# A change to a kernel

A Trainium2 kernel in raw Bass. Each change is traced through the code before it is run; then its result is given, and at the end why.

## The inputs

From the reference program:

~~~python
D_MODEL = 1024
BATCH = 1
SEQ = 256
DEPTH = 2
GRID_W = 64
CTX_LEN = 256
HEAD_DIM = 64
N_HEADS_A = 8
N_KV_A = 2
N_HEADS_B = 8
N_HEADS_C = 8
N_KV_C = 2
MIX_WIDTH = HEAD_DIM * (N_HEADS_A + N_HEADS_B + N_HEADS_C)
Q_BLOCK = 128
NB_ROWS = 8
NB_COLS = 16
WINDOW = 128
ROPE_THETA = 10000.0
EPS = 1e-6
IN_SIZES = (
    N_HEADS_A * HEAD_DIM, N_KV_A * HEAD_DIM, N_KV_A * HEAD_DIM,
    N_HEADS_B * HEAD_DIM, N_HEADS_B * HEAD_DIM, N_HEADS_B * HEAD_DIM,
    N_HEADS_C * HEAD_DIM, N_KV_C * HEAD_DIM, N_KV_C * HEAD_DIM,
    MIX_WIDTH,
)
IN_WIDTH = sum(IN_SIZES)
NSA_HEADS = 8
NSA_KV_GROUPS = 2
NSA_REP = NSA_HEADS // NSA_KV_GROUPS
CMP_LEN = 32
CMP_STRIDE = 16
CMP_HIDDEN = 128
SEL_BLOCK = 64
SEL_TOPK = 16
WINDOW_2 = 512
MOBA_HEADS = 8
MOBA_BLOCK = 256
MOBA_TOPK = 3
D_FF = 2816
NEG = -1e30
TINY = 1e-30
FORCE_BONUS = 1e4
NSA_WIDTH = NSA_HEADS * HEAD_DIM
NSA_KV_WIDTH = NSA_KV_GROUPS * HEAD_DIM
MOBA_WIDTH = MOBA_HEADS * HEAD_DIM
def setup_inputs(seed=0):
    out = dict(first_inputs(seed))
    for name, value in second_inputs(seed + 1).items():
        if name != "x":
            out[name + "_2"] = value
    return out
def setup_inputs(seed=0):
    import zlib
    import numpy as np
    out = dict(_drawn_inputs(seed))
    spreads = {}
    factors = {'q_norm_a': 8.0,
     'k_norm_a': 8.0,
     'rpb_b': 8.0,
     'sink_c': 8.0,
     'ffn1_norm_2': 8.0,
     'mix_norm_2': 8.0,
     'cmpk_pos_2': 8.0,
     'cmpv_pos_2': 12.953,
     'ffn2_norm_2': 8.0,
     'final_norm_2': 31.999}
    for name, (base, spread) in spreads.items():
        noise = np.random.default_rng([zlib.crc32(name.encode()), seed]).standard_normal(out[name].shape)
        drawn = base * np.exp(spread * noise) if base else spread * noise
        out[name] = __import__('jax').numpy.asarray(drawn.astype(out[name].dtype))
    for name, factor in factors.items():
        out[name] = (out[name] * factor).astype(out[name].dtype)
    return out
~~~

## The kernel

This version passes the check below. Parts that the changes do not touch are left out, as marked.

~~~python
from contextlib import ExitStack
from dataclasses import asdict, dataclass
import numpy as np
import concourse.bass as bass
from concourse import mybir
F32 = mybir.dt.float32
F32R = mybir.dt.float32r
ACT = mybir.ActivationFunctionType
ALU = mybir.AluOpType
AX = mybir.AxisListType
P = 128
D = 1024
KT = D // P
T = 256
TT = T // P
HD = 64
# ... lines 17 to 19 left out
GRID_W = 64
NB_ROWS, NB_COLS = 8, 16
assert T // GRID_W <= NB_ROWS
LAYERS = 2
# ... lines 24 to 27 left out
PW = 256
# ... lines 29 to 44 left out
class Stage:
# ... lines 46 to 50 left out
    units: int = 0
# ... lines 52 to 60 left out
COUNTED = ("panels", "steps", "ticks", "units", "groups", "pairs", "turns", "norms", "xtiles", "merges", "cmps", "tiles")
# ... lines 62 to 65 left out
def block1_stages(l):
# ... lines 67 to 70 left out
        of = [token_tiles(m, j, ctx) for j in pairs_of(m)]
# ... lines 72 to 78 left out
    def attn(m):
        ada = ADA_IN[m][2] if ctx else 0
        return Stage("attn" + m, l, panels=ada, ticks=ada,
                     units=24 if ctx else 16, groups=12 if ctx else 8, pairs=8 if ctx else 4)
# ... lines 83 to 87 left out
def block2_stages():
    down = Stage("down1", 0, panels=DOWN_PANELS, steps=4, ticks=DOWN_PANELS + 3)
    return [Stage("up1", 0, panels=FT, steps=FT, ticks=FT), down,
# ... lines 91 to 97 left out
            Stage("attn", 0, panels=2 * D // PW, ticks=2 * D // PW, units=24, groups=12, pairs=8),
# ... lines 99 to 104 left out
    one = {}
    at = dict.fromkeys(COUNTED, 0)
# ... lines 107 to 114 left out
    two = {}
    start = dict(at)
    for s in block2_stages():
        s.at = dict(at)
        two[s.name] = s
# ... lines 120 to 125 left out
def tick_tables():
    of_panel, of_step = {}, {}
    for s in [*ONE.values(), *TWO.values()]:
        p, q, t = s.at["panels"], s.at["steps"], s.at["ticks"]
        if s.name.startswith("down"):
# ... lines 131 to 133 left out
            for i, e in enumerate(DOWN_STEP_ENDS):
                of_step[q + i] = t + ends.index(e) + 1
            assert len(ends) == s.ticks
            continue
# ... lines 138 to 161 left out
def turn_slots(m, nq):
    if m == "B":
        slots = [[], [], [], []]
    elif m == "C":
        slots = [[("q", 2), ("q", 3)], [("k", 0), ("k", 1)], [("q", 0), ("q", 1)], []]
        slots = slots if nq == 4 else [slots[2], slots[1], [], []]
    elif nq == 4:
# ... lines 169 to 186 left out
for _name, _n in (("ones", P), ("sel", 2), ("eps", 1), ("ident", P),
# ... lines 188 to 206 left out
def program(nc, ctx, xin, smallg, small1, small2, consts, rpb, weights, out):
    def sb(name, cols, dt=F32):
        return ctx.enter_context(nc.sbuf_tensor(name, [P, cols], dt))
    def sem(name):
        return ctx.enter_context(nc.semaphore(name))
# ... lines 212 to 246 left out
    psum = ctx.enter_context(nc.psum_tensor("bank", [P, 8 * 512], F32))
    banks = [psum[:, i * 512:(i + 1) * 512] for i in range(8)]
    def const(name, rows=slice(0, P)):
        a, b = CONST[name]
        return cst[rows, a:b]
    ident, ones, eps = const("ident"), const("ones"), const("eps")
# ... lines 253 to 282 left out
    scores, negmax, exped, normed = sem("scores"), sem("negmax"), sem("exped"), sem("probs_normed")
    probT, probT_out, pv = sem("probs_turned"), sem("probs_turned_out"), sem("values_added")
    omul, uhi, usplit = sem("heads_gated"), sem("u_hi_ready"), sem("u_split_ready")
# ... lines 286 to 295 left out
    inv_cols, scale_rows, inva_ready = sem("token_inverses"), sem("token_inverses_over_rows"), sem("latent_inverses_copied")
    pool_tile, q_roped = sem("latents_normed_by_gpsimd"), sem("queries_roped")
    folded, fold_out = sem("column_groups_added"), sem("added_groups_read")
    gate_last, gate_tanh, gate_last_out = sem("gate_last_quarter"), sem("gate_last_tanh"), sem("gate_last_quarter_out")
    x_weighted = sem("residual_weighted")
    x_done = sem("residual_done")
    last_inverse, last_weighed = sem("far_last_inverses_turned"), sem("far_last_gate_weighed")
    dve_chain, act_chain = sem("dve_chain"), sem("act_chain")
    stored = sem("stored")
    L = PER_LAYER
    grows = {
        loaded[0]: (0, 16), loaded[1]: (0, 16), gates_in: (16, 0), compress_in[0]: (16, 0), compress_in[1]: (48, 0),
        hi_ready: (2 * (L["panels"] - len(PLAIN)), 4), lo_ready: (2 * (L["panels"] - len(PLAIN)), 4),
        folded: (3, 0), fold_out: (3, 0),
        tick: (L["ticks"], 2), tile_done: (L["tiles"], 0), freed: (L["steps"], 2),
        sqa_ready: (4 * L["norms"], 0), acca_ready: (L["norms"], 0), std_ready: (L["norms"], 0), suma_done: (L["norms"], 0), pool_chain: (2 * (L["norms"] - 1), 0),
# ... lines 312 to 314 left out
        scores: (L["units"], 0), negmax: (L["units"], 0), exped: (L["units"], 0), normed: (L["units"], 0),
        probT: (L["groups"], 0), probT_out: (L["groups"], 0), pv: (L["groups"], 0),
        omul: (L["pairs"], 0), uhi: (L["pairs"], 0), usplit: (L["pairs"], 0), roped: (4, 0),
# ... lines 318 to 325 left out
    def now(s, n):
        if Place.layer is not None:
            n = n + Place.layer * grows[s][0]
        if Place.turn is not None and grows[s][1]:
            n = n + Place.turn * grows[s][1]
        return n
    class Chain:
        def __init__(self, s):
            self.s, self.n = s, 0
        def next(self):
            self.n += 1
            return now(self.s, self.n)
# ... lines 338 to 387 left out
    def step_main(s):
        return psum[:, 1024 * (s % 2):1024 * (s % 2) + 1024].rearrange("p (c t) -> p c t", c=2)[:, :, 0:T]
    def step_rest(s):
        return psum[:, 1024 * (s % 2):1024 * (s % 2) + 1024].rearrange("p (c t) -> p c t", c=2)[:, :, T:2 * T]
# ... lines 392 to 401 left out
    class Unit:
# ... lines 403 to 405 left out
        blocks: list
# ... lines 407 to 409 left out
    class Step:
        units: list
        copies: list
        adds: list
        pair: int
        first: bool
        last: bool
        deferred: list
        cmp: bool = False
# ... lines 419 to 426 left out
        one = bias[:, a:a + T]
# ... lines 428 to 431 left out
        one = bias[:, BIASES:BIASES + P]
# ... lines 433 to 435 left out
    def attention_plan(blk, mixer, with_ctx):
        steps, pairs = [], []
# ... lines 438 to 440 left out
        if blk == 1:
            gqa = mixer != "B"
            def context():
                for p in range(NPAIR):
                    idx = p // 2 if gqa else p
                    units, adds = [], []
                    for e in range(2):
                        h = 2 * p + e
                        keys = k_split(idx, e, 512, T, 2 * T)
                        units.append(Unit([(q_split(p, e, T + qt * P), keys, qt * T, T) for qt in range(TT)],
# ... lines 451 to 456 left out
                    steps.append(Step(units, [(0, 512)], adds, len(pairs), True, True, [(qt, qt * P) for qt in range(TT)]))
# ... lines 458 to 460 left out
            for p in range(NPAIR):
                idx = p // 2 if gqa else p
                for qt in range(TT):
                    units, adds = [], []
                    for e in range(2):
# ... lines 466 to 471 left out
                        units.append(Unit([(q_split(p, e, qt * P), k_split(idx, e, 512, 0, 512), 0, 512)],
# ... lines 473 to 478 left out
                    steps.append(Step(units, [(0, 512)], adds, len(pairs), qt == 0, qt == 1, [(0, qt * P)]))
# ... lines 480 to 483 left out
        for p in range(NPAIR):
            g = p // 2
            for qt in range(TT):
                w = (qt + 1) * P
                units, adds = [], []
                for e in range(2):
                    h = 2 * p + e
                    units.append(Unit([(q_split(p, e, qt * P), k_split(2 * k + g, e, T, 0, w), k * T, w) for k in range(2)],
# ... lines 492 to 500 left out
                steps.append(Step(units, copies, adds, len(pairs), qt == 0, qt == 1, [], cmp=qt == 0))
            pairs.append((p, 0))
        for p in range(NPAIR):
            units, adds = [], []
            for e in range(2):
                units.append(Unit([(q_split(p, e, T + qt * P), k_split(4 + p, e, T, 0, (qt + 1) * P), qt * T, (qt + 1) * P)
# ... lines 507 to 514 left out
            steps.append(Step(units, [(0, T), (T + P, P)], adds, len(pairs), True, True, [(qt, qt * P) for qt in range(TT)]))
# ... lines 516 to 525 left out
        _, _, heads, tiles = head_part(j, wctx)
# ... lines 527 to 533 left out
    def stat(u, field, n):
        a = (u % 8) * 8 + field
        return stats[:, a:a + n]
    def stat2(g, field, n):
        one = stat(2 * g, field, 1)
        return bass.AP(one.tensor, one.offset, [list(one.ap[0]), [8, 2], [1, n]])
# ... lines 540 to 546 stand in the diff
    def turn_bank(b):
        return banks[4 + b % 3]
    def probs(u):
        return work[:, (u % 4) * 512:(u % 4) * 512 + 512]
    def probsT(g):
        return tok[:, PT0 + (g % 2) * 1024:PT0 + (g % 2) * 1024 + 1024]
    def by_head(ap, c, n):
        return ap.rearrange("p (e q) -> p e q", e=2)[:, :, c:c + n]
# ... lines 555 to 574 left out
    def gate_of(blk, pair):
        i, c = pair
        return gates[:, i * 512 + c * T:i * 512 + c * T + T]
    def u_of(part, blk, pair):
        i, c = pair
# ... lines 580 to 584 left out
    def _(sp):
# ... lines 586 to 589 left out
        for n in range(ADA_FIRST):
# ... lines 591 to 594 left out
            for i, part in enumerate(parts):
# ... lines 596 to 608 left out
        for layer in range(LAYERS):
            Place.layer = layer
            first = layer * L["panels"]
            for i, n in enumerate(RAWS):
# ... lines 613 to 616 left out
                sp.dma_start(raw_of(m, 0, PAN), weights[first + m]).then_inc(landed(m)[0], 16)
                if m == cmp0:
                    sp.dma_start(gates[:, 1792:1792 + KT * 32], weights[first + NSA_G][:, 0:KT * 32]).then_inc(gates_in, 16)
                    sp.dma_start(tok[:, 3584:3584 + PAN], weights[first + kv0 + 1]).then_inc(compress_in[0], 16)
                if n == TWO["nsa_q"].at["panels"]:
                    for q0, q1 in ((0, 8), (8, 12), (12, 16)):
                        to = compress_weights(1, q0)
                        to = bass.AP(to.tensor, to.offset, [list(to.ap[0]), [1, (q1 - q0) * P]])
                        sp.dma_start(to, weights[first + kv0 + 3][:, q0 * P:q1 * P]).then_inc(compress_in[1], 16)
# ... lines 626 to 631 left out
    def _(pool):
# ... lines 633 to 640 left out
        chain = Chain(pool_chain)
# ... lines 642 to 689 left out
    def _(act):
        chain = Chain(act_chain)
        Place.layer = Place.turn = None
        def round_half(n, h):
# ... lines 694 to 701 left out
            act.activation(slot_hi(n, a, b), raw_of(n, a, b), ACT.Copy).then_inc(hi_ready, 1)
# ... lines 703 to 716 left out
        def modulate_first(k, n):
            st = ONE["ada", 0]
            def rows(j):
                begin(st.at["steps"] + j)
                r = ROWS0 + (j % 2) * PW
                act.activation(tok[:, r:r + PW], banks[5 + j % 2][:, 0:PW], ACT.Copy).then_inc(freed, 1)
            for t in range(KT // 2):
                rows(2 * t)
                rows(2 * t + 1)
                if t < 2:
                    round_half(n, t)
                for kt in (2 * t, 2 * t + 1):
                    for part, normed in ((0, lat_normed), (1, ctx_normed)):
                        act.wait_ge(normed, kt + 1)
# ... lines 731 to 734 left out
        def second_norm():
# ... lines 736 to 747 left out
            act.activation(inva, banks[5][:, 0:T], ACT.Copy).then_inc(inva_ready, 1)
# ... lines 749 to 764 left out
            act.activation(invb, banks[5][:, 0:T], ACT.Copy).then_inc(invb_ready, 1)
# ... lines 766 to 779 left out
        def attention(blk, mixer, with_ctx, st):
            steps, pairs = attention_plan(blk, mixer, with_ctx)
            g0, p0 = st.at["groups"], st.at["pairs"]
            late = late_gate(mixer, st.layer) if blk == 1 else 0
            sooner = 2 if blk == 1 and mixer == "A" and with_ctx else 0
            for i in range(len(steps) + 6):
                if late and i == 2:
                    act.wait_ge(gate_last, late)
                    w = 2 * T if with_ctx else T
                    act.activation(gates[:, 1536:1536 + w], late_bank(mixer, st.layer)[:, 0:w], ACT.Tanh, scale=0.5).then_inc(gate_tanh, 1)
                for r, slot in enumerate(ADA_SLOTS[mixer] if st.panels and blk == 1 else ()):
                    n, row = st.at["panels"] + r, ADA_ROW[mixer] + r
                    if i == slot + 1:
# ... lines 793 to 795 left out
                        act.activation(cmpw[:, 0:PW], banks[7][:, 0:PW], ACT.Copy).then_inc(row_out, 1)
                j = i - 2
                if 0 <= j < len(steps):
                    g = g0 + j
                    act.wait_ge(probT, now(probT, g + 1))
# ... lines 801 to 807 stand in the diff
                for r, slot in enumerate(ADA_SLOTS[mixer] if st.panels and blk == 1 else ()):
                    if 0 <= i + sooner - slot - 4 < 2:
                        round_half(st.at["panels"] + r + 2, i + sooner - slot - 4)
                if i < len(steps):
                    g = g0 + i
                    for e, un in enumerate(steps[i].units):
                        u = 2 * g + e
                        act.wait_ge(negmax, now(negmax, u + 1))
                        if e == 0 and g >= 2:
                            act.wait_ge(probT, now(probT, g - 1))
                        for k, (c, w, sink, _) in enumerate(un.segs):
# ... lines 819 to 821 left out
                            x = act.activation(probs(u)[:, c:c + w], score_bank(u, st)[:, c:c + w], ACT.Exp, bias=stat(u, k, 1),
                                               scale=1.0 if un.bias is None and un.added is None else -1.0, accum_out=stat(u, 2 + k, 1))
                        x.then_inc(exped, 1)
                for r, slot in enumerate(GATE_SLOTS if blk == 2 else ()):
# ... lines 826 to 828 left out
                if 0 <= j < len(steps) and steps[j].last:
                    pr = steps[j].pair
                    act.wait_ge(omul, now(omul, p0 + pr + 1))
                    act.activation(u_of(ahi, blk, pairs[pr]), gated(p0 + pr), ACT.Copy).then_inc(uhi, 1)
        def turns(b, top, bottom):
            act.wait_ge(turned, now(turned, b + 1))
            act.activation(*top, ACT.Copy)
            act.activation(*bottom, ACT.Copy).then_inc(turn_out, 1)
        def turns_hi(b, dst, scale=1.0):
            act.wait_ge(turned, now(turned, b + 1))
            act.activation(dst, tile4(turn_bank(b)[:, :], dst.shape[1]), ACT.Copy, scale=scale).then_inc(turn_hi, 1)
# ... lines 840 to 843 left out
        for l in range(LAYERS):
# ... lines 845 to 857 left out
            for m in MIX1:
                def qkv(m):
                    st = ONE["qkv" + m, l]
                    s, tiles = st.at["steps"] - 1, st.at["tiles"]
                    for j in range(st.panels):
                        n = st.at["panels"] + j
                        if j in pairs_of(m):
                            round_panel(n + 2)
                            continue
                        s += 1
                        if j - 1 in pairs_of(m):
                            sec = (Q1, K1, V1)[j // 2]
                            last = token_tiles(m, j - 1, wctx) - 1
                            act.wait_ge(freed, s)
                            if m == "B" and j < 4:
                                (hi, _), per, w, scale = near_tiles(j - 1, wctx)
                                for tt in range(last + 1):
                                    act.wait_ge(*((tile_done, tiles + tt + 1) if tt < last else (tick, PANEL_TICK[n])))
                                    act.activation(hi[:, tt * per:(tt + 1) * per, 0:w], tile4(step_banks(s)[tt % 2][:, :], per), ACT.Copy,
                                                   scale=scale).then_inc(near_hi, 1)
                                    if tt % 2:
                                        s += tt < last
                                tiles += last
                                round_panel(n + 2)
                                continue
                            for tt in range(last + 1):
                                act.wait_ge(*((tile_done, tiles + tt + 1) if tt < last else (tick, PANEL_TICK[n])))
                                e = act.activation(tok[:, sec + tt * 512:sec + (tt + 1) * 512], step_banks(s)[tt % 2][:, :], ACT.Copy)
                                if tt % 2:
                                    e.then_inc(freed, 1)
                                    s += tt < last
                            tiles += last
                            round_panel(n + 2)
                            continue
                        late = m == "A" and j == 2
# ... lines 893 to 899 left out
                        for c in range(2 if full else 1):
                            bk = step_banks(s)[c][:, :].rearrange("p (t w) -> p t w", t=2)
                            for a, w, (sec, col) in [(x[2], x[3], (x[0], x[1])) for x in kinds]:
                                dst = tok[:, sec:sec + 2048].rearrange("p (t w) -> p t w", t=4)[:, 2 * c:2 * c + 2, col:col + w]
                                e = act.activation(dst, bk[:, :, a:a + w], ACT.Copy)
# ... lines 905 to 914 left out
                        if late:
# ... lines 916 to 922 left out
                        if late and wctx:
# ... lines 924 to 946 left out
                def wout(m):
                    st = ONE["wout" + m, l]
                    for q in range(4):
                        if m == "C" and wctx:
# ... lines 951 to 957 left out
                            if q == 2:
                                continue
# ... lines 960 to 963 left out
                        elif q % 2:
# ... lines 965 to 1003 left out
        for layer in range(LAYERS):
# ... lines 1005 to 1008 left out
            def up(st, first_hidden):
                s0, n0 = st.at["steps"], st.at["panels"]
                with act.Fori(0, FT // 2) as turn:
# ... lines 1012 to 1014 left out
                    for j in range(2):
# ... lines 1016 to 1019 left out
                        act.activation(tile4(up_rest(j), 2), step_rest(s), ACT.Copy).then_inc(rest_out, 1)
# ... lines 1021 to 1026 left out
                        act.activation(dst, gu[:, T:2 * T], ACT.Copy).then_inc(hhi_ready, 1)
                    Place.turn = None
            def residual_rest(s, factor):
# ... lines 1030 to 1032 left out
                act.activation(tile4(work[:, 2048:2560], 2), step_rest(s), ACT.Copy, scale=factor).then_inc(rest2_out, 1)
            def down(st, next_weight):
                last = st.name == "down2" and layer == LAYERS - 1
                if last:
                    act.activation(warm[:, :], eps, ACT.Sqrt)
                for n in range(DOWN_PANELS):
                    if not last or n + 2 < DOWN_PANELS:
                        round_half(st.at["panels"] + n + 2, 0)
                    for j, e in enumerate(DOWN_STEP_ENDS):
                        if (e - 1) // NB == n:
                            if j < RESTS:
                                residual_rest(st.at["steps"] + j, 0.5)
                            if last:
                                continue
                            act.wait_ge(freed, now(freed, st.at["steps"] + j + 1))
                            norm_hi(next_weight, (2 * j, 2 * j + 1))
                    if not last or n + 2 < DOWN_PANELS:
# ... lines 1050 to 1056 left out
            q0, kv0, m0 = (TWO[x].at["panels"] for x in ("nsa_q", "nsa_kv", "moba_qkv"))
            round_panel(q0)
            begin(s)
            act.wait_ge(rcol_turned, now(rcol_turned, 1))
            act.activation(rcol[:, :], banks[7][:, T:T + 4:2], ACT.Copy).then_inc(rcol_ready, 1)
# ... lines 1062 to 1068 left out
            act.activation(gate_rows, step_banks(s)[0], ACT.Copy).then_inc(freed, 1)
            round_panel(q0 + 1)
            def tokens(name, c):
# ... lines 1072 to 1077 left out
                for tt in range(TT):
                    act.wait_ge(*((tick, now(tick, PANEL_TICK[n])) if tt else (tile_done, now(tile_done, st.at["tiles"] + c + 1))))
# ... lines 1080 to 1082 left out
                    elif name == "nsa_kv":
# ... lines 1084 to 1090 left out
            def compress_out(j):
                s = TWO["nsa_kv"].at["steps"] + 2 * j + 1
                begin(s)
                act.activation(compress_rows(j), step_banks(s)[0][:, 0:P], ACT.Copy).then_inc(freed, 1)
# ... lines 1095 to 1127 left out
            act.activation(kct[0:32, 0:HD], banks[7][0:32, 0:HD], ACT.Copy).then_inc(cm_act, 1)
# ... lines 1129 to 1140 left out
            act.activation(cmp_keys_part(0, 1), cmp_keys_from(1), ACT.Copy).then_inc(cm_act, 1)
# ... lines 1142 to 1152 left out
            act.activation(pcT, banks[7][:, 0:T], ACT.Copy).then_inc(cm_act, 1)
# ... lines 1154 to 1158 left out
            for j in range(4):
# ... lines 1160 to 1165 left out
                act.activation(ahi[:, H2 + 2048 + j * 512:H2 + 2048 + (j + 1) * 512],
                               work[:, (j % 2) * 1024 + 512:(j % 2) * 1024 + 1024], ACT.Copy).then_inc(mhi_ready, 1)
# ... lines 1168 to 1187 left out
    def _(dve):
# ... lines 1189 to 1207 left out
        def weighted_rope_tables():
            a = NSMALL1 + SMALL1["qn"][0]
            for to, name, first in zip(rope_q, ("cos1", "sin1", "nsin1"), (0, 0, HALF)):
                to, table = tile4(to, TT), tile4(const(name), TT)
# ... lines 1212 to 1215 left out
        def second_norm(k):
            st = ONE["wout" + MIX1[-1], 0]
            n = st.at["panels"] + 3
            def normed(kt):
# ... lines 1220 to 1277 left out
        def modulate_first(k, n):
# ... lines 1279 to 1291 left out
            for t in range(KT // 2):
                pair_modulation(t)
                for kt in (2 * t, 2 * t + 1):
                    for part, normed in ((0, lat_normed), (1, ctx_normed)):
                        a = kt * 2 + part
                        dve.scalar_tensor_tensor(x_first(kt)[:, part * T:(part + 1) * T], x_of(kt, part * T, (part + 1) * T),
                                                 moda[:, a:a + 1], inv[part], ALU.mult, ALU.mult).then_inc(normed, 1)
# ... lines 1299 to 1338 left out
        def attention(blk, mixer, with_ctx, st):
            steps, pairs = attention_plan(blk, mixer, with_ctx)
            g0, p0 = st.at["groups"], st.at["pairs"]
            late = late_gate(mixer, st.layer) if blk == 1 else 0
# ... lines 1343 to 1348 left out
            for i in range(len(steps) + 6):
# ... lines 1350 to 1356 left out
                if far_tail and j == len(steps) - 2:
                    y = gated(p0 + steps[j].pair)
                    dve.wait_ge(last_inverse, 1)
                    dve.wait_ge(usplit, p0 + steps[j].pair - 1)
                    dve.wait_ge(gate_last_out, late)
                    dve.scalar_tensor_tensor(y, out_bank[:, T:2 * T], 0.5, gate_of(1, pairs[-1]), ALU.mult,
                                             ALU.mult).then_inc(last_weighed, 1)
                if far_tail and j == len(steps) - 1:
                    dve.wait_ge(pv, now(pv, g0 + j + 1))
                    dve.wait_ge(last_weighed, 1)
                    dve.tensor_tensor(y, out_bank[:, 0:T], y, ALU.mult).then_inc(omul, 1)
                elif 0 <= j < len(steps) and steps[j].last:
                    pr = steps[j].pair
                    dve.wait_ge(pv, now(pv, g0 + j + 1))
                    if p0 + pr - 1 >= 1:
                        dve.wait_ge(usplit, now(usplit, p0 + pr - 1))
                    y = gated(p0 + pr)
                    if late and pairs[pr][0] == NPAIR - 1:
                        dve.wait_ge(gate_last_out, late)
# ... lines 1376 to 1384 left out
                    m.then_inc(omul, 1)
# ... lines 1386 to 1391 left out
                if 0 <= j < len(steps) and not steps[j].deferred:
                    for e, un in enumerate(steps[j].units):
# ... lines 1394 to 1404 left out
                        m.then_inc(normed, 1)
# ... lines 1406 to 1413 left out
                for e in range(2 if i < len(steps) else 0):
                    un, u = steps[i].units[e], 2 * (g0 + i) + e
# ... lines 1416 to 1448 left out
                if late and i == 2:
                    dve.wait_ge(gate_tanh, late)
                    w = 2 * T if with_ctx else T
                    g = gates[:, 1536:1536 + w]
                    dve.scalar_tensor_tensor(g, g, 1.0, late_bank(mixer, st.layer)[:, 0:w], ALU.add, ALU.mult).then_inc(gate_last_out, 1)
                j = i - 1
                if 0 <= j < len(steps) and steps[j].deferred:
                    g, un = g0 + j, steps[j].units[0]
# ... lines 1457 to 1465 left out
                    o.then_inc(normed, 2)
                j = i - 5
                if 0 <= j < len(steps) and steps[j].last:
                    pr = steps[j].pair
                    dve.wait_ge(uhi, now(uhi, p0 + pr + 1))
# ... lines 1471 to 1514 left out
        def rope(src, dst, heads, cos, sin, nsin, rows=P, dup=False):
# ... lines 1516 to 1535 left out
        for l in range(LAYERS):
# ... lines 1537 to 1621 left out
            def qkv(m):
                st = ONE["qkv" + m, l]
                for j in range(st.panels):
                    n = st.at["panels"] + j + 2
                    late = m == "A" and j == 2
# ... lines 1627 to 1663 left out
            def wout(m):
# ... lines 1665 to 1671 left out
                for q in range(4):
                    s = st.at["steps"] + q
                    if m == "C" and wctx:
                        if q >= 2:
                            dve.wait_ge(last_latents, q - 1)
                            residual_c(q, 0).then_inc(lat_done, 1)
                            continue
# ... lines 1679 to 1683 left out
                        continue
# ... lines 1685 to 1726 left out
        for layer in range(LAYERS):
# ... lines 1728 to 1764 left out
            def down(st, rests, k, weight):
                n = 0
                last = st.name == "down2" and layer == LAYERS - 1
                for j in range(4):
                    while (n + 1) * NB < DOWN_STEP_ENDS[j]:
                        if not last or n + 2 < DOWN_PANELS:
# ... lines 1771 to 1774 left out
                    if j and not last:
                        norm_lo(k, weight, j - 1)
                    if j and last:
# ... lines 1778 to 1786 left out
                if last:
# ... lines 1788 to 1795 left out
            def rotate(tt, what):
# ... lines 1797 to 1800 left out
                elif what == "nsa_k":
# ... lines 1802 to 1807 left out
            q0, kv0, m0 = (TWO[x].at["panels"] for x in ("nsa_q", "nsa_kv", "moba_qkv"))
            sq0, skv0, s0 = (TWO[x].at["steps"] for x in ("nsa_q", "nsa_kv", "moba_qkv"))
            split_panel(q0)
# ... lines 1811 to 1817 left out
            split_panel(q0 + 1)
# ... lines 1819 to 1839 left out
            rope(kct[0:32, 0:HD], kct[0:32, P:2 * P], 1, *[const(x)[0:32] for x in ("cosc", "sinc", "nsinc")], rows=32, dup=True)
# ... lines 1841 to 1881 left out
            g0 = tile4(gT[:, :], 2).rearrange("p q (h b) -> p q h b", b=3)[:, :, :, 0]
            dve.tensor_tensor(tile4(cstat[:, 0:16], 2), tile4(cstat[:, 0:16], 2), g0, ALU.mult).then_inc(dve_chain, 1)
# ... lines 1884 to 1895 left out
            for j in range(4):
# ... lines 1897 to 1901 left out
                for branch, m in enumerate((m1, m2)):
# ... lines 1903 to 1932 left out
        for j in range(3):
            dve.tensor_tensor(x_pair(j), x_pair(j), bcast(banks[5][:, 0:T], 1, 2), ALU.mult).then_inc(x_done, 1)
        for kt in (KT - 2, KT - 1):
            m = dve.scalar_tensor_tensor(x_of(kt), x_of(kt), smg[:, 8 + kt:9 + kt], banks[5][:, 0:T], ALU.mult, ALU.mult)
        m.then_inc(x_done, 1)
    @block.tensor
    def _(pe):
        Place.layer = Place.turn = None
        def mm3(dst, whi_, wlo_, xhi_, xlo_, start, stop):
            pe.matmul(dst, whi_, xhi_, start=start, stop=False, skip_group_check=True)
            pe.matmul(dst, whi_, xlo_, start=False, stop=False, skip_group_check=True)
            return pe.matmul(dst, wlo_, xhi_, start=False, stop=stop, skip_group_check=True)
        def mm2(bank, whi_, wlo_, xhi_, start, stop):
            pe.matmul(bank.rearrange("p (c t) -> p c t", c=2), whi_, with_rest(xhi_), start=start, stop=False, skip_group_check=True)
            return pe.matmul(bank[:, 0:T], wlo_, xhi_, start=False, stop=stop, skip_group_check=True)
        def need(n, half):
# ... lines 1949 to 1954 left out
        def feature_major(n, dst, m, rhs, blocks=range(NB), inputs=None, begins=True, ends=True):
            bl = list(blocks)
# ... lines 1957 to 1970 left out
        def feature_major_rest(n, bank, m, rhs, inputs=None, blocks=range(NB)):
            for b in blocks:
# ... lines 1973 to 1978 left out
        def token_major(n, dst, blk, tt, width=PW, inputs=None, tiles=range(KT), fresh=True):
# ... lines 1980 to 2005 left out
        def token_half(n, half, banks_of, blk, s, done=(), near=None):
            for quarter in range(2):
                for tt, bank in enumerate(banks_of):
                    if half + quarter == 0 and tt in done:
                        continue
# ... lines 2011 to 2028 left out
        def warming(n, bank=banks[5], source=work[:, 2048:2560]):
            for _ in range(n):
                pe.matmul(bank[:, 0:T], ones, source[:, 0:T], start=True, stop=True, skip_group_check=True)
        def to_columns(rows, dst):
            for e in range(2):
                o = pe.matmul(dst[:, 2 * e:2 * e + 2], rows[:, e * P:(e + 1) * P], const("sel"),
# ... lines 2035 to 2043 left out
        def token_sums(bank, squares, ready, steps, done=None):
# ... lines 2045 to 2052 left out
        def over_rows_of_tokens(bank, part):
            pe.wait_ge(inv_cols, part + 1)
            for tt in range(TT):
                one = cstat[:, 4 * part + 2 * tt:4 * part + 2 * tt + 1]
                col = bass.AP(one.tensor, one.offset, [list(one.ap[0]), [0, P]])
                o = pe.transpose(bank[:, tt * P:(tt + 1) * P], col, ident)
# ... lines 2059 to 2072 left out
        def turn(b, blocks):
            if b - 2 >= 1:
                pe.wait_ge(turn_out, now(turn_out, b - 2))
            for k, src in enumerate(blocks):
                o = pe.transpose(turn_bank(b)[:, k * P:(k + 1) * P], src, ident)
            o.then_inc(turned, 1)
        def attention(blk, mixer, with_ctx, st, ahead):
            steps, pairs = attention_plan(blk, mixer, with_ctx)
# ... lines 2081 to 2086 stand in the diff
                    if i < 2:
                        pe.wait_ge(freed, now(freed, st.at["steps"] - 1 + i))
                    if g >= 2:
                        pe.wait_ge(exped, now(exped, 2 * g - 2))
                    if blk == 1 and i == 4 and late_part(mixer, st.layer):
                        turned_all = ONE["turn" + mixer, st.layer]
                        pe.wait_ge(turn_out, turned_all.at["turns"] + turned_all.turns)
                    units = steps[i].units
                    masks = units[0].masks
                    for k in range(len(units[0].parts)):
                        for a, b in ((0, 0), (0, 1), (1, 0)):
                            for e in range(2):
                                q, keys, c, w = units[e].parts[k]
                                o = pe.matmul(score_bank(2 * g + e, st)[:, c:c + w], q[a], keys[b], start=k + a + b == 0, stop=a == 1,
                                              skip_group_check=True)
                                if a == 1 and k == len(units[0].parts) - 1 and not masks:
                                    o.then_inc(scores, 1)
                    for k, (c, n, pick, rows) in enumerate(masks):
                        for e in range(2):
                            o = pe.matmul(score_bank(2 * g + e, st)[:, c:c + n], rounded(e, pick, P), rounded(e, rows, n),
# ... lines 2107 to 2109 left out
                if late and i == 1:
                    last_gate(mixer, st.layer)
                j = i - 2
                if blk == 2 and j == 0:
                    pe.wait_ge(turn_out, now(turn_out, TWO["turn_moba"].at["turns"] + 2 * TT))
                if 0 <= j < len(steps):
# ... lines 2116 to 2129 stand in the diff
                for r, slot in enumerate(ADA_SLOTS[mixer] if st.panels and blk == 1 else ()):
                    row = ADA_ROW[mixer] + r
                    if i == slot + 2:
                        pe.wait_ge(row_out, row + 1)
                        c = MOD_COLS + 4 * row
                        to_columns(cmpw[:, 0:PW], banks[7][:, c:c + 4]).then_inc(row_turned, 1)
                j = i - 3
                if blk == 2 and i == len(steps) + 2:
# ... lines 2138 to 2153 stand in the diff
                        pe.matmul(out_bank[:, 0:T], vblk[:, pr * P:(pr + 1) * P], pcT, start=True, stop=False,
                                  skip_group_check=True)
                    for k, (e, v, c, n, q0, start) in enumerate(step.adds):
                        o = pe.matmul(out_bank[e * HD:(e + 1) * HD, q0:q0 + n], v, probsT(g)[:, c:c + n],
                                      start=start, stop=k >= len(step.adds) - 2, skip_group_check=True)
                    o.then_inc(pv, 1)
                if far_tail and j == len(steps) - 2:
                    g = g0 + len(steps) - 1
                    pe.wait_ge(normed, 2 * g + 2)
                    pe.transpose(out_bank[:, T + P:2 * T], inverse_rows(blk, g, 0), ident).then_inc(last_inverse, 1)
                if blk == 1 and i >= len(steps):
                    ahead(i - len(steps))
                for r, slot in enumerate(ADA_SLOTS[mixer] if st.panels and blk == 1 else ()):
# ... lines 2167 to 2185 left out
        for l in range(LAYERS):
# ... lines 2187 to 2223 left out
            def qkv(m):
                st = ONE["qkv" + m, l]
                s = st.at["steps"] - 1
                for j in range(st.panels):
                    n = st.at["panels"] + j
                    if j in pairs_of(m):
                        tiles = token_tiles(m, j, wctx)
                        pair = [step_banks(s + 1 + tt // 2)[tt % 2] for tt in range(tiles)]
                        near = near_tiles(j, wctx)[1:3] if m == "B" and j < 4 else None
                        token_half(n, 0, pair, 1, s + 1, done=(0, 1) if j == 0 else (), near=near)
                        token_half(n + 1, 1, pair, 1, s + 1, near=near)
                        s += tiles // 2
                        continue
                    if j - 1 in pairs_of(m):
                        continue
                    s += 1
                    if m == "A" and j == 0 and wctx:
                        continue
# ... lines 2242 to 2244 left out
                    if m == "A" and j == 0:
                        for kt in range(KT):
# ... lines 2247 to 2254 left out
                            for tt, d in enumerate(dst):
                                xh, xl = (act_x(x, 1, kt, tt * P, (tt + 1) * P) for x in (ahi, alo))
                                o = mm3(d, xh, xl, wh, wl, kt == 0 and tt % 2 == 0, kt == KT - 1)
                    else:
                        for tt, d in enumerate(dst):
# ... lines 2260 to 2263 left out
            def qkv_ahead(m, k):
# ... lines 2265 to 2267 left out
                for tt in tiles:
                    if tt == 0:
                        take(s)
                    if m == "B":
                        feature_quarter(st.at["panels"], 0, 0, step_banks(s)[tt], tt, *near_tiles(0, wctx)[1:3])
                        continue
# ... lines 2274 to 2280 left out
            def gate(m):
# ... lines 2282 to 2284 left out
                for j in range(2):
                    n, s = st.at["panels"] + j, st.at["steps"] + j
                    take(s)
                    for c in range(1 if j and late_gate(m, l) and not late_part(m, l) else 2):
                        split = j == 1 and (wctx or m == "A" and c == 1)
                        to = late_bank(m, l) if c and late_part(m, l) and j else step_banks(s)[c]
                        o = feature_major(n, to[:, 0:w], c,
# ... lines 2292 to 2298 left out
                        if slots[2 * j + c] and b == ONE["turn" + m, l].at["turns"]:
# ... lines 2300 to 2302 left out
                            if ONE["attn" + m, l].at["pairs"] >= 1:
                                pe.wait_ge(omul, now(omul, ONE["attn" + m, l].at["pairs"]))
# ... lines 2305 to 2309 left out
                        if split and late_part(m, l):
                            feature_major(n, to[:, 0:w], c,
                                          lambda b: (act_x(ahi, 1, b, 0, w), act_x(alo, 1, b, 0, w)),
                                          range(4, 6), begins=False, ends=False)
                        elif split:
                            feature_major(n, to[:, 0:w], c,
# ... lines 2316 to 2324 left out
            def wout_tile(kt, halves, done=()):
                st, at = ONE["woutC", l], ONE["attnC", l]
                for c in halves:
                    if c in done:
                        continue
# ... lines 2330 to 2369 left out
            def wout(m):
# ... lines 2371 to 2377 left out
                for j in range(2):
                    n = st.at["panels"] + j
                    for c in range(2):
                        if m == "C" and j == 0:
                            continue
                        s = st.at["steps"] + 2 * j + c
                        take(s)
                        if m == "C" and wctx and j == 1:
                            if c == 0:
                                wout_last_tiles(n)
                            continue
# ... lines 2389 to 2412 left out
        for layer in range(LAYERS):
# ... lines 2414 to 2417 left out
            def up_turn(st, k, sums):
                for j in range(2):
                    n, s = st.at["panels"] + j, st.at["steps"] + j
                    take(s)
                    late = sums is norm_both
                    turn = 4 if late else 6
                    for blocks in (range(0, turn), range(turn, NB)) if j == 0 else (range(NB),):
                        for c in range(2):
                            o = feature_major_rest(n, step_banks(s)[c], c, lambda b: act_x(ahi, 2, b, 0, T),
                                                   inputs=(x_split, 8 * k, 1) if j == 0 and c == 0 else None, blocks=blocks)
                            if sums is not None and j == 0 and (c, blocks[0]) == ((1, turn) if late else (0 if sums is norm_last else 1, 0)):
# ... lines 2429 to 2460 left out
            def tok_panels(name, width=PW, which=None):
                st = TWO[name]
                for j in range(st.panels) if which is None else (which,):
                    n, s = st.at["panels"] + j, st.at["steps"] + j
                    take(s)
                    first = name == "cmp_kv"
# ... lines 2467 to 2543 left out
            pe.transpose(banks[7][:, 0:P], kct[:, P:2 * P], ident).then_inc(cm_pe, 1)
# ... lines 2545 to 2616 left out
def columns(w, c0, width=PW):
    k = w.shape[0] // P
    return w[:, c0:c0 + width].reshape(k, P, width).transpose(1, 0, 2).reshape(P, k * width)
def weight_stream(a):
# ... lines 2621 to 2629 left out
    def pair(w, c0):
# ... lines 2631 to 2633 left out
    at = {"A": (0, hb, 0), "B": (768, 1280, 1), "C": (2304, 2816, 2)}
# ... lines 2635 to 2671 left out
    for l in range(LAYERS):
        w_in = a["w_in_2"][l]
        def ffn(which):
# ... lines 2675 to 2678 left out
            blocks = np.concatenate([columns(wd, m * PW) for m in range(D // PW)], 1)
# ... lines 2680 to 2711 left out
    def put(name, v, rows=P):
# ... lines 2713 to 2751 left out
def bias_tiles(rpb):
    t = np.arange(T)
    row, col = t // GRID_W, t % GRID_W
    dr = row[None, :] - row[:, None] + NB_ROWS - 1
    dc = np.clip(col[None, :] - col[:, None] + NB_COLS - 1, 0, 2 * NB_COLS - 2)
    tiles = rpb.reshape(LAYERS * NH, 2 * NB_ROWS - 1, 2 * NB_COLS - 1)[:, dr, dc]
    first = np.clip(col - NB_COLS // 2, 0, GRID_W - NB_COLS)
    tiles = np.where((col[None, :] >= first[:, None]) & (col[None, :] < first[:, None] + NB_COLS), tiles, NEG)
    tiles = tiles.reshape(LAYERS * NPAIR, 2, TT, P, T).transpose(0, 2, 3, 1, 4)
    return tiles.reshape(LAYERS * NPAIR * TT, P, 2 * T)
def small_tiles(a):
    s1 = np.zeros((P, LAYERS, NSMALL1), np.float32)
    s2 = np.zeros((P, LAYERS, NSMALL2), np.float32)
    for l in range(LAYERS):
# ... lines 2766 to 2772 left out
        for k, x in enumerate(("cmpk_pos_2", "cmpv_pos_2")):
            p0 = SMALL2["pos"][0] + 16 * k
# ... lines 2775 to 2783 left out
    both = np.concatenate([a["x"][0].T.reshape(KT, P, T), a["ctx"][0].T.reshape(KT, P, T)], 2)
# ... lines 2785 to 2795 left out
~~~

## The check

Each version is built for the chip and then run in the instruction-level simulator with its race detector on. The run must end, and the outputs must be finite and agree with the reference within bounds. A version can fail by a data race, a semaphore race, a deadlock, NaN or inf, wrong values, a read of memory that it has not written, or a refusal by the build. The simulator fills memory that was never written with NaN and refuses most reads of bytes that still belong to an earlier tile.

## Change 1, to the kernel above

~~~diff
--- before.py
+++ after.py
@@ -540,7 +540,14 @@
     def inverse_rows(blk, g, k):
         a = (K1, M2 + 1536)[blk - 1] + (g % 4) * 2 * P + k * P
         return tok[:, a:a + P]
-    prob_banks = psum[:, 4 * 512:6 * 512]
+    def prob_half(h, c):
+        return banks[4 + h][:, c // 2:c // 2 + HD]
+    def turned_from(c, n):
+        x = psum[:, 4 * 512:6 * 512].rearrange("p (h e x) -> p h e x", h=2, e=2)[:, :, :, c // 2:(c + n) // 2]
+        return x.rearrange("p h e (b q) -> p h e b q", q=HD)
+    def turned_to(g, c, n):
+        x = probsT(g).rearrange("p (e x) -> p e x", e=2)[:, :, c:c + n]
+        return x.rearrange("p e (b h q) -> p h e b q", h=2, q=HD)
     out_bank = banks[6]
     def late_bank(m, l):
         return banks[7 if late_part(m, l) else 6]
@@ -801,7 +808,13 @@
                     if g >= 2:
                         act.wait_ge(pv, now(pv, g - 1))
                     for c, n in steps[j].copies:
-                        o = act.activation(by_head(probsT(g), c, n), by_head(prob_banks, c, n), ACT.Copy)
+                        to, turned_in = turned_to(g, c, n), turned_from(c, n)
+                        if n == 512:
+                            o = act.activation(to.rearrange("p h e b q -> p h (e b) q"),
+                                               turned_in.rearrange("p h e b q -> p h (e b) q"), ACT.Copy)
+                            continue
+                        for b in range(n // P):
+                            o = act.activation(to[:, :, :, b, :], turned_in[:, :, :, b, :], ACT.Copy)
                     o.then_inc(probT_out, 1)
                 if blk == 1 and 3 <= i + sooner < 5:
                     round_half(ONE["gate" + mixer, st.layer].at["panels"] + 3, i + sooner - 3)
@@ -2081,6 +2094,22 @@
             g0, p0 = st.at["groups"], st.at["pairs"]
             late = late_gate(mixer, st.layer) if blk == 1 else 0
             far_tail = blk == 1 and mixer == "C" and not with_ctx
+            def turn_probs(g, e, c, d, h):
+                rows = slice(h * HD, (h + 1) * HD)
+                return pe.transpose(prob_half(h, e * 512 + d), probs(2 * g + e)[rows, c:c + P], ident[rows, h * HD:(h + 1) * HD])
+            def out_bank_free(j):
+                if late and j == 0:
+                    pe.wait_ge(gate_last_out, late)
+                if steps[j].first and p0 + steps[j].pair >= 1:
+                    pe.wait_ge(omul, now(omul, p0 + steps[j].pair))
+                if steps[j].deferred:
+                    pe.wait_ge(normed, now(normed, 2 * (g0 + j) + 2))
+            def spread(j, k, h):
+                rows, q0 = slice(h * HD, (h + 1) * HD), T + steps[j].deferred[k][1] + h * HD
+                pe.transpose(out_bank[:, q0:q0 + HD], inverse_rows(blk, g0 + j, k)[rows], ident[rows, h * HD:(h + 1) * HD])
+            def whole_spread(j, k):
+                q0 = T + steps[j].deferred[k][1]
+                pe.transpose(out_bank[:, q0:q0 + P], inverse_rows(blk, g0 + j, k), ident)
             for i in range(len(steps) + 3):
                 if i < len(steps):
                     g = g0 + i
@@ -2116,14 +2145,30 @@
                     g = g0 + j
                     if g >= 1:
                         pe.wait_ge(probT_out, now(probT_out, g))
+                    between = i >= 3 and bool(steps[i - 3].deferred)
+                    held = len(steps[i - 3].deferred) if between else 0
                     for e, un in enumerate(steps[j].units):
                         if steps[j].deferred:
                             pe.wait_ge(exped, now(exped, 2 * g + e + 1))
                         else:
                             pe.wait_ge(normed, now(normed, 2 * g + e + 1))
-                        for c, d in un.blocks:
-                            o = pe.transpose(prob_banks[:, e * 512 + d:e * 512 + d + P], probs(2 * g + e)[:, c:c + P], ident)
-                    o.then_inc(probT, 1)
+                        for k, (c, d) in enumerate(un.blocks):
+                            last = k - len(un.blocks) + held if e else -1
+                            if last < 0:
+                                o = turn_probs(g, e, c, d, 0)
+                            else:
+                                if last == 0:
+                                    out_bank_free(i - 3)
+                                spread(i - 3, last, 0)
+                            o = turn_probs(g, e, c, d, 1)
+                    for k in range(held):
+                        c, d = steps[j].units[1].blocks[k - held]
+                        o = turn_probs(g, 1, c, d, 0)
+                        if k == held - 1:
+                            o.then_inc(probT, 1)
+                        spread(i - 3, k, 1)
+                    if not held:
+                        o.then_inc(probT, 1)
                 for r, slot in enumerate(GATE_SLOTS if blk == 2 else ()):
                     if i == slot and i < len(steps) + 2:
                         branch_gate(st, r)
@@ -2138,16 +2183,12 @@
                     ahead(2)
                 if 0 <= j < len(steps):
                     g, step = g0 + j, steps[j]
-                    if late and j == 0:
-                        pe.wait_ge(gate_last_out, late)
-                    if step.first and p0 + step.pair >= 1:
-                        pe.wait_ge(omul, now(omul, p0 + step.pair))
                     if far_tail and j == len(steps) - 1:
                         pe.wait_ge(last_weighed, 1)
-                    elif step.deferred:
-                        pe.wait_ge(normed, now(normed, 2 * g + 2))
-                        for k, q0 in step.deferred:
-                            pe.transpose(out_bank[:, T + q0:T + q0 + P], inverse_rows(blk, g, k), ident)
+                    elif not (step.deferred and i < len(steps) + 2):
+                        out_bank_free(j)
+                        for k in range(len(step.deferred)):
+                            whole_spread(j, k)
                     pe.wait_ge(probT_out, now(probT_out, g + 1))
                     if step.cmp:
                         pr = pairs[step.pair][0]
~~~

### Trace

1. Hunks in order.
- Hunk 1: `prob_banks` goes. `prob_half(h, c)` is 64 columns of bank 4+h at c//2. `turned_from` and `turned_to` are five-dim views of banks 4-5 and `probsT(g)`.
- Hunk 2 (ACT): each copy becomes one merged activation for n == 512, else one per 128-block. `probT_out` is still incremented on the last `o`.
- Hunk 3 (PE): helpers `turn_probs` (64-row transposes into banks 4 and 5), `out_bank_free` (waits on `gate_last_out`, `omul`, `normed`), `spread` (64-row transpose into bank 6), `whole_spread`.
- Hunk 4 (PE, j = i-2): half transposes, interleaved with the spreads of step i-3; the `probT` increment moves.
- Hunk 5 (PE, j = i-3): the three waits and the spread become conditional; the far_tail wait on `last_weighed` stays.

2. Layout. `turn_probs(g, e, c, d, h)` takes queries h*64..h*64+63 (partitions), keys c..c+127, with `ident[rows, h*64:(h+1)*64]`, the diagonal 64x64 block. The output is [128, 64] fp32 at bank 4+h, column e*256 + d/2. For e=1, d=384: columns 448..511, inside the bank. Both SBUF operands start at partition 0 or 64, and the output at partition 0, which fits the tile-position rule in the Trainium skill, "TensorE: Matmul & The Clock Gate".
`turned_from`: index h*512 + e*256 + b*64 + q, with d = c + b*128 giving d/2 = c/2 + b*64. This matches the writer. `turned_to`: e*512 + c + b*128 + h*64 + q, the old column e*512 + d + query. The mapping is the same permutation as before.

3. ACT views. n=512: merging `(e b)` needs stride e = 4 * stride b. Destination 512 = 4*128, source 256 = 4*64. Both hold, leaving three free dims. `copies = [(0, T), (T + P, P)]`: n=256 gives b=0,1 at source 0..63 and 64..127; c=384 gives source 192..255. These are the images of the blocks the old copy read, so no unwritten PSUM is read. `n // P` is at least 1 for the printed copies, so `o` is bound; the NSA `copies` are in lines left out.

4. Are the three waits always issued? Take step j3 = i-3.
- Deferred and i < len+2: hunk 5 skips them. Hunk 4 runs, since j = i-2 < len, with `held` = len(deferred), 1 or 2. For e=1, `last = k - len(blocks) + held` reaches 0 when held <= len(blocks). Block 1 has 512 key columns, four blocks; MOBA's copies cover three. `out_bank_free(i - 3)` is called once, before the first `spread`.
- Deferred and i = len+2: hunk 5 calls `out_bank_free` and `whole_spread`.
- Not deferred: hunk 5 calls `out_bank_free`, with no spread.
- far_tail last step: old code also waited on `omul` only when `step.first`; that step has qt=1, so `first` is false, and j is not 0. Nothing is lost. With i = len+2 hunk 4 is idle, so no spread is issued, as before.
Every step keeps its waits.

5. Can the earlier waits deadlock? At trip i, PE waits `omul >= p0 + pair` before `probT` g+1 with g = g0+i-2. That `omul` needs `pv` of step i-4 (issued in trip i-1), and `usplit` two pairs back. DVE trip numbering for `omul` is in lines left out; ACT's `uhi` in trip i comes after its `probT` wait there, and is issued only when its step is `last`. The `usplit >= p0+pr-1` needed counts pair pr-2, whose `uhi` ACT issues in a trip whose `probT` was already sent. In the old code the same waits stood later in the same PE trip. Does anything they need follow `probT` g+1? ACT waits for it at the head of its trip i, then runs exps of step i. `normed` of step i-3 needs exps from trip i-3. `gate_last_out` (i=3) needs `gate_tanh` in ACT trip 2 and DVE trip 2. DVE, before `omul` for step i-4, handles `negmax` only of steps whose scores PE sent in earlier trips. All these precede ACT's trip-i wait. No cycle shows in the printed lines.

6. Out bank contents. `spread(j, k, h)` writes columns 256 + q0 + h*64, 64 wide, from `inverse_rows(blk, g, k)[rows]`. The old loop was `for k, q0 in step.deferred`, with k the first tuple field. The lists are `[(qt, qt * P)]` and `[(0, qt * P)]`, so the field equals the position. Written-bits: the spreads precede this step's `adds`, and follow the previous step's `pv` matmuls as before. For a qt=1 step, the qt=0 step's adds are finished groups in trip i-1. The order on bank 6 is unchanged.

7. Row tiles on one bank. The Trainium skill, "PSUM — Partial Sum Buffer", states that different row tiles must not access one bank at once and that software must separate them; a collision is raised. Sequence for held=0: (h0, bank 4), (h1, bank 5), alternating. Each bank sees one row tile only. The preceding score matmuls go to `score_bank`.
For held=1, four blocks, e=1: k=0..2 alternate as above; k=3: `spread` h0 to bank 6, turn h1 to bank 5; then turn h0 to bank 4 (`probT`), `spread` h1 to bank 6.
For held=2: S(0,h0) b6, T h1 b5, S(1,h0) b6, T h1 b5, T h0 b4, S(0,h1) b6, T h0 b4, S(1,h1) b6.
Bank 6 is written from rows 0-63 and later from rows 64-127, all 128 partitions, with no semaphore between. Does order separate them? Between the last h0 spread and the first h1 spread stand T h1 (b5) and T h0 (b4). T h0 uses the same rows as the h0 spread and streams after it; matmuls start and complete in program order per the TensorE page. The h1 spread follows T h1 on its own rows, and starts no sooner than T h0. So the h0 spread has streamed out before the h1 spread streams. The hardware gap is one 64-column matmul; whether a checker accepts this as ordering, the Trainium skill does not say.

8. Neighbours after the last spread. Next on bank 6 come the `step.cmp` matmul or the `adds`, 128-row operands, behind `pe.wait_ge(probT_out, g + 1)`, which is already met. A full-row matmul shares rows 64-127 with the spread, so it is not a disjoint row tile. Before: `pv` of trip i-1, then scores, then turns.

9. `probT` placement. With `held` above 0 it sits on the last h0 turn, after every h1 turn in program order, and with `held` 0 on the last h1 turn, after every h0 turn, so all of banks 4-5 is complete when it fires. The trailing spread writes bank 6 while ACT reads banks 4 and 5: different banks. One increment per step in both branches. Readers of the spread columns wait on `pv`, or in the far tail on `last_inverse`, both of which come later on PE. `probs` reuse waits on `probT` g-1, which still covers all reads. `probT_out >= g` still guards the rewriting of banks 4-5.

10. Weighing. Layout, counts and waits close. The riskiest new access is `spread(i - 3, k, 1)` into bank 6 after `spread(i - 3, last, 0)` from the other row tile; it is closed by `turn_probs(g, 1, c, d, 0)` standing between them. A bank conflict report there is the first alternative, a build refusal of the 64-row transposes or two-bank views the second. The forecast is a pass.

Verdict before the run: it passes the check (chance of passing: 66 in 100).

### Result

The version failed with a data race.

~~~text
PsumBankConflict: PSUM bank conflict (core 0): PE WRITE(bank) and the earlier PE WRITE(bank) both use PSUM bank 6, partitions 0-31, and nothing orders them: the earlier instruction is PE instruction #567 and engine PE is only synchronized with PE instructions through #536. PSUM collision: two Tensor Engine matmuls from different row tiles (stationary operands at SBUF partitions 0 and 64, tiling mode 64x128) write the same PSUM bank quadrant (partitions 0-127 and 0-127) without ordering. The PE array runs different row tiles of one tiling mode concurrently; on trn2 this is NRT error 1004 (PSUM_COLLISION) at 4 or more fp32 columns per matmul and silently wrong sums at 1-2 columns.
Prior Instruction I-7469 :  PE Matmult wait:S[probs_normed]>=2 out=[dt.float32@bank_set+3328:[[4096, 128], [1, 64]]] in=[dt.float32@consts_sb_set+131:[[907, 64], [1, 64]], dt.float32@token_major_set+2048:[[6144, 64], [1, 128]]] start_tensor_calc=True stop_tensor_calc=True is_transpose=True tile_size=(64, 128) tile_position=(0, 0) 
Current Instruction I-7472 :  PE Matmult out=[dt.float32@bank_set+3392:[[4096, 128], [1, 64]]] in=[dt.float32@consts_sb_set+58243:[[907, 64], [1, 64]], dt.float32@token_major_set+395264:[[6144, 64], [1, 128]]] start_tensor_calc=True stop_tensor_calc=True is_transpose=True tile_size=(64, 128) tile_position=(64, 0) 
~~~

## Trying a fix

PE #567 is the row-0 half of `spread`, at 3328 = bank 6 + 256. The current instruction, at 3392, is its row-64 half, 64 columns on. Both come from context steps, `held` 2, and write all 128 partitions. The turns between them are queue order only; PE is synchronized through #536. Splitting the old full-row transpose set this off. A repair can put a completion wait between the halves. `probT` can supply it once both remaining row-0 turns precede the row-64 spreads. The same slip stands between steps: without context, the second step of a pair is not `first`, skips `omul`, and its row-0 spread follows the previous step's row-64 spread. The `probT` increment precedes that spread, so `probT_out` does not cover it; the previous `pv` does.

~~~diff
--- before.py
+++ after.py
@@ -2105,4 +2105,6 @@
                 if steps[j].deferred:
                     pe.wait_ge(normed, now(normed, 2 * (g0 + j) + 2))
+                    if g0 + j >= 1:
+                        pe.wait_ge(pv, now(pv, g0 + j))
             def spread(j, k, h):
                 rows, q0 = slice(h * HD, (h + 1) * HD), T + steps[j].deferred[k][1] + h * HD
@@ -2165,9 +2167,9 @@
                         c, d = steps[j].units[1].blocks[k - held]
                         o = turn_probs(g, 1, c, d, 0)
-                        if k == held - 1:
-                            o.then_inc(probT, 1)
+                    o.then_inc(probT, 1)
+                    if held:
+                        pe.wait_ge(probT, now(probT, g + 1))
+                    for k in range(held):
                         spread(i - 3, k, 1)
-                    if not held:
-                        o.then_inc(probT, 1)
                 for r, slot in enumerate(GATE_SLOTS if blk == 2 else ()):
                     if i == slot and i < len(steps) + 2:
~~~

The row-64 spreads now wait for a turn issued after every row-0 spread, and a row-0 spread waits for the previous step's last `pv` matmul, which follows its row-64 spreads. Both increments are already issued by PE when their waits stand, so neither can deadlock, and the totals stay. Remaining risks are a checker that discounts an engine's wait on its own increment, and mixed 64-row and 128-row accesses on one bank. A pass is likelier than not. Chance of passing: 77 in 100.

The patched version passed the check.

The run confirms a clean check, though not on a chip. Each hunk's need is untested alone. The patch cures the fault, giving up the interleaving of row-64 spreads with row-0 turns. "Both come from context steps, `held` 2" is false: the two spreads, both of k=0, are three ids apart, as in the trace's sequence for held=1; for held=2, which is what a context step has, they would be five apart. "without context" is too narrow: those `qt` steps also run with context. On `first` steps past pair 0, `omul` already orders the halves, so the `pv` wait is redundant.

## Why change 1 failed

The deciding rule is in the message and in the Trainium skill, "PSUM — Partial Sum Buffer": different row tiles may not use one bank at once, and software must synchronize them. Before the change each spread was one 128-row transpose, so bank 6 was not written by spreads from two row tiles. The skill page gives error 1004 for overlapping row-tile writes of 4 or more columns, and these have 64. Whether two intervening transposes prevent overlap on a chip is not run.

The trace in hindsight. Step 7 found the pair and cited the rule, then dismissed it: "So the h0 spread has streamed out before the h1 spread streams." Program-order start and completion do not stop a later matmul from starting before an earlier one has drained, and the Trainium skill's TensorE page shows row tiles starting about 4 ns apart.

The step's own words, "with no semaphore between", together with the cited rule, already gave the bank conflict. Step 10 repeated the error with "it is closed by `turn_probs(g, 1, c, d, 0)`". The patched version puts a wait on `probT` there instead.

The "one 64-column matmul" of step 7 is an estimate of the gap in time that no page or message supports. Step 6's "The order on bank 6 is unchanged" holds for issue order. It leaves out the next step: where `steps[j].first` is false, no wait between one step's h1 spread and the following h0 spread covered the h1 spread. The patched version adds the wait on `pv` for that.

To carry over. When a change splits a 128-row matmul or transpose into 64-row tiles, list every PSUM bank whose same 32-partition quadrant is written from both row tiles, within a step and from one step to the next, and look for a completion semaphore between those writes. Queue order and intervening matmuls to other banks do not count as that synchronization.
